# A change to a kernel

A Trainium2 kernel in raw Bass. Each change is traced through the code before it is run; then its result is given, and at the end why.

## The inputs

From the reference program:

~~~python
D_MODEL = 1024
BATCH = 1
SEQ = 512
DEPTH = 1
CHUNK = 64
EPS = 1e-6
GMLP_BLOCK = 128
GMLP_GROUPS = 4
GMLP_GROUP_DIM = 128
GMLP_WIDTH = GMLP_GROUPS * GMLP_GROUP_DIM
HG_HEADS = 8
HG_DK = 128
HG_DV = D_MODEL // HG_HEADS
HG_WIDTH = HG_HEADS * HG_DK
HG_VWIDTH = HG_HEADS * HG_DV
N_BRANCH = 2
D_FF = 4 * D_MODEL
IN_SPLITS = (GMLP_WIDTH, GMLP_WIDTH, HG_WIDTH, HG_WIDTH, HG_VWIDTH, HG_VWIDTH, D_MODEL, D_MODEL)
IN_COLS = sum(IN_SPLITS)
DEPTH_2 = 2
N_EVEN = (DEPTH_2 + 1) // 2
N_ODD = DEPTH_2 // 2
D_FF_2 = 2816
N_MOD = 9
ATT_HEADS = 4
ATT_QK_DIM = 64
ATT_V_DIM = 2 * ATT_QK_DIM
QK_COLS = ATT_HEADS * 2 * ATT_QK_DIM
ATT_WIDTH = ATT_HEADS * ATT_V_DIM
Q_BLOCK = 128
POOL_WINDOWS = (2, 4, 8, 16)
POOL_GROUPS = len(POOL_WINDOWS)
POOL_WIDTH = D_MODEL // 2
POOL_GROUP_DIM = POOL_WIDTH // POOL_GROUPS
AB_IN_WIDTH = 2 * QK_COLS + ATT_WIDTH + POOL_WIDTH
MIX_WIDTH = ATT_WIDTH + POOL_WIDTH
CONV_WIDTH = D_MODEL
CONV_K = 3
_drawn_inputs = setup_inputs
def setup_inputs(seed=0):
    out = dict(first_inputs(seed))
    for name, value in second_inputs(seed + 1).items():
        if name != "x":
            out[name + "_2"] = value
    return out
def setup_inputs(seed=0):
    import zlib
    import numpy as np
    out = dict(_drawn_inputs(seed))
    spreads = {}
    factors = {'gmlp_ln_g': 2.988,
     'gmlp_ln_b': 7.623,
     'hg_norm_g': 2.676,
     'qk_norm_g_2': 8.0,
     'lambda_q1_2': 64.0,
     'lambda_k1_2': 200.0,
     'lambda_q2_2': 4.299,
     'lambda_k2_2': 2.82,
     'subln_g_2': 2.913}
    for name, (base, spread) in spreads.items():
        noise = np.random.default_rng([zlib.crc32(name.encode()), seed]).standard_normal(out[name].shape)
        drawn = base * np.exp(spread * noise) if base else spread * noise
        out[name] = __import__('jax').numpy.asarray(drawn.astype(out[name].dtype))
    for name, factor in factors.items():
        out[name] = (out[name] * factor).astype(out[name].dtype)
    return out
~~~

## The kernel

This version passes the check below. Parts that the changes do not touch are left out, as marked.

~~~python
from contextlib import ExitStack
import concourse.bass as bass
from concourse import mybir
F32 = mybir.dt.float32
F32R = mybir.dt.float32r
I32 = mybir.dt.int32
U8 = mybir.dt.uint8
ALU = mybir.AluOpType
ACT = mybir.ActivationFunctionType
AX = mybir.AxisListType
ds = bass.ds
P = 128
# ... lines 13 to 20 left out
    def one(self, name):
        assert self.names[self.cursor % self.per] == name, (name, self.names[self.cursor % self.per])
        self.cursor += 1
        return 1
    def after(self, name, i=0):
        k = self.base + self.place[name] + 1
        return k + i * self.per if isinstance(i, int) else i * self.per + k
    def before(self, i=0):
# ... lines 29 to 37 left out
):
    _, S, D = x.shape
    DK = D // P
    NT = S // P
    PAN = 2 * P
    UNIT = DK * PAN
# ... lines 44 to 69 left out
    U_AB = U_ABO = U_C = U_CO = 0
    for l in range(2):
        for j in range(2):
            if j == 1:
                if l == 0:
                    U_AB, U_ABO, u = u, u + 8, u + 12
# ... lines 76 to 83 left out
    with ctx:
# ... lines 85 to 97 left out
        w_hi = sb("w_hi", [P, 2, UNIT], F32R)
        w_lo = sb("w_lo", [P, 2, UNIT], F32R)
# ... lines 100 to 106 left out
        ssq, rstd = stats[:, 0, :], stats[:, 1, :]
# ... lines 108 to 110 left out
        ones = sb("ones", [P, P], F32)
        half_ones = sb("half_ones", [P, P], F32)
        ident = sb("ident", [P, P], F32)
# ... lines 114 to 121 left out
        eps_col = sb("eps_col", [P, 1], F32)
# ... lines 123 to 127 left out
        ident_r = sb("ident_r", [P, P], F32R, cursor[0])
        causal_r = sb("causal_r", [P, P], F32R, cursor[0] + 4 * P)
# ... lines 130 to 137 left out
        b_hi = ar("b_hi", [P, DK, S], F32R, 48)
        b_lo = ar("b_lo", [P, DK, S], F32R, 64)
# ... lines 140 to 177 left out
        qk = ar("qk", [P, 8, S], F32, 0)
        vv = ar("vv", [P, NT, S], F32, 16)
        pu = ar("pu", [P, 4, S], F32, 24)
        pr = ar("pr", [P, 2, 2, S], F32, 32)
        wt = ar("wt", [P, 2, S], F32, 40)
# ... lines 183 to 187 left out
        po = ctx.enter_context(nc.psum_tensor("po", [P, 2, 2, S], F32))
        pm = ctx.enter_context(nc.psum_tensor("pm", [P, 4, S], F32))
        raw_landed = [sem("raw_landed0"), sem("raw_landed1")]
        hi_done = sem("weight_hi_act")
        lo_done = sem("weight_lo_dve")
        chunk_done = sem("chunk_done")
# ... lines 194 to 216 left out
        s_a_act, s_a_dve, s_a_pe = sem("at_act"), sem("at_dve"), sem("at_pe")
# ... lines 218 to 285 left out
        mods = Steps(s_mods, [f"{n}0{j}" for j in range(3) for n in ("gain", "gate")] + ["sub8", "pair"]
                     + [f"{n}1{j}" for j in range(3) for n in ("gain", "gate")])
        ffn_act, ffn_dve = {}, {}
        ba, bd = 0, 1
        for l in range(2):
            for j in range(2):
                for g, n in enumerate(GROUPS):
                    ffn_act[l, j, g] = Steps(s_w_act, ["hi"], reps=n // 2, base=ba)
# ... lines 294 to 314 stand in the diff
            names_p += [f"t{tile[k]}"]
            if i == 1:
# ... lines 317 to 333 stand in the diff
        names = []
        for g, w in enumerate(WIN):
            for m in range(w.bit_length() - 1):
                names += [f"pa{g}{m}", f"pb{g}{m}"]
            names += [f"pd{g}", f"pm{g}", f"pf{g}"]
        win_pool = Steps(s_win, names)
        at_act, at_dve, at_pe = Steps(s_a_act, names_a), Steps(s_a_dve, names_d), Steps(s_a_pe, names_p)
        cv_act = Steps(s_c_act, ["hi"], reps=PAIRS)
        cv_dve = Steps(s_c_dve, ["z"] + [f"{n}{it}{b}" for it in range(PAIRS) for n in ("y0", "y1", "y2", "lo")
# ... lines 343 to 359 left out
        def taken(eng, un, banks=2):
            s = un % 2
            eng.wait_ge(out_taken[s], un - s + 2 + banks)
# ... lines 363 to 369 left out
        def _(sp):
# ... lines 371 to 387 left out
            def load(slot, free, src):
                if free is not None:
                    sp.wait_ge(lo_done, free)
# ... lines 391 to 434 left out
            def load_heads(slot, un, h):
                sp.wait_ge(lo_done, 2 * un - 2)
# ... lines 437 to 463 left out
        def _(pool):
            pool.memset(ones[:, :], 1.0).then_inc(consts_ready, 1)
            pool.memset(half_ones[:, :], 0.0).then_inc(consts_ready, 1)
            pool.memset(ident[:, :], 0.0).then_inc(consts_ready, 1)
# ... lines 468 to 481 left out
            pool.memset(eps_col[:, :], EPS).then_inc(consts_ready, 1)
# ... lines 483 to 517 left out
        def _(pe):
            def product(slot, un, kc, hi, lo, wait_k=None, ks=None, between=None, wait_hi=None):
                pe.wait_ge(lo_done, at(un, 2, 1))
                pe.wait_ge(out_taken[slot], at(un, 1, 2 - slot))
                if wait_hi is not None:
                    for k in range(kc):
                        wait_hi(k)
                        if k == DK // 2:
                            pe.wait_ge(lo_done, at(un, 2, 2))
                        for b in range(2):
                            c = slice(k * PAN + b * P, k * PAN + (b + 1) * P)
                            pe.matmul(po[:, slot, b, :], w_hi[:, slot, c], hi[:, k, :], start=(k == 0), stop=False)
                            pe.matmul(po[:, slot, b, :], w_lo[:, slot, c], hi[:, k, :], start=False, stop=False)
                        wait_k(k)
                        for b in range(2):
                            c = slice(k * PAN + b * P, k * PAN + (b + 1) * P)
                            mm = pe.matmul(po[:, slot, b, :], w_hi[:, slot, c], lo[:, k, :],
                                           start=False, stop=(k == kc - 1))
                            if k == kc - 1:
                                mm.then_inc(chunk_done, 1)
                    return
                half_seen = False
                ks = ks or list(range(kc))
                order = [(k, b) for k in ks for b in range(2)]
                if wait_k is None:
                    order = [(k, b) for b in range(2) for k in ks]
                for k, b in order:
                    if between is not None and (k, b) == (ks[0], 1):
                        between()
                    if wait_k is not None and b == 0:
                        wait_k(k)
                    if k >= DK // 2 and not half_seen:
                        half_seen = True
                        pe.wait_ge(lo_done, at(un, 2, 2))
                    wh = w_hi[:, slot, k * PAN + b * P:k * PAN + (b + 1) * P]
                    wl = w_lo[:, slot, k * PAN + b * P:k * PAN + (b + 1) * P]
                    o = po[:, slot, b, :]
                    pe.matmul(o, wh, hi[:, k, :], start=(k == ks[0]), stop=False)
                    pe.matmul(o, wh, lo[:, k, :], start=False, stop=False)
                    mm = pe.matmul(o, wl, hi[:, k, :], start=False, stop=(k == ks[-1]))
                    if k == ks[-1]:
                        mm.then_inc(chunk_done, 1)
            def product_tokens(slot, un, wait_k=None, between=None):
# ... lines 561 to 563 left out
                for t in range(NT):
                    if between is not None and t == NT // 2:
                        between()
                    for k in range(DK):
# ... lines 568 to 572 left out
                        wh, wl = w_hi[:, slot, k * PAN:(k + 1) * PAN], w_lo[:, slot, k * PAN:(k + 1) * PAN]
# ... lines 574 to 578 left out
            def product_tail(slot, un, kc, hi, lo, name, wait_k=None):
                pe.wait_ge(lo_done, 2 * un + 1)
                pe.wait_ge(out_taken[slot], un + 2 - slot)
                for b, cols_ in ((0, slice(0, S)), (1, H[0]), (1, H[1])):
                    for k in range(kc):
# ... lines 584 to 587 left out
                        wh = w_hi[:, slot, k * PAN + b * P:k * PAN + (b + 1) * P]
                        wl = w_lo[:, slot, k * PAN + b * P:k * PAN + (b + 1) * P]
# ... lines 590 to 681 left out
            def sixteenth(slot, un, tokens, j):
# ... lines 683 to 685 left out
                if tokens:
                    o = po[:, slot, :, :].rearrange("p b (t n) -> p (b t) n", n=PAN)
                    t = j // 4
                    for k in range(2 * (j % 4), 2 * (j % 4) + 2):
                        ah, al = a_hi[:, k, t * P:(t + 1) * P], a_lo[:, k, t * P:(t + 1) * P]
                        wh, wl = w_hi[:, slot, k * PAN:(k + 1) * PAN], w_lo[:, slot, k * PAN:(k + 1) * PAN]
# ... lines 692 to 694 left out
                else:
                    b, k = divmod(j, DK)
                    wh = w_hi[:, slot, k * PAN + b * P:k * PAN + (b + 1) * P]
                    wl = w_lo[:, slot, k * PAN + b * P:k * PAN + (b + 1) * P]
# ... lines 699 to 702 left out
                if j % 8 == 7:
                    mm.then_inc(chunk_done, 1)
            product(0, U_HG, DK, a_hi, a_lo, normed("mix"), wait_hi=normed_hi("mix"))
# ... lines 706 to 708 left out
            def pair(p, tokens):
# ... lines 710 to 715 left out
                for n, v in enumerate([LV] + list(range(LV))):
# ... lines 717 to 724 left out
                    for t in range(2 * NT):
                        if v == LV:
                            ks, qs = kk[:, t * P:(t + 1) * P], qq[:, t * P:(t + 1) * P]
                        else:
                            ks, qs = kl[:, v % 2, t * P:(t + 1) * P], ql[:, v % 2, t * P // 2:(t + 1) * P // 2]
# ... lines 730 to 786 left out
            def down(u0, kc, wait_k, then=None):
                if then is None:
                    with pe.Fori(0, 2) as i:
                        for v in range(2):
                            product(v, i * 2 + u0 + v, kc, b_hi, b_lo, wait_k if v == 0 else None)
                    return
                for v in range(3):
                    product(v % 2, u0 + v, kc, b_hi, b_lo, wait_k if v == 0 else None)
# ... lines 795 to 818 left out
            def ffn(l, j):
# ... lines 820 to 823 left out
                for g, n in enumerate(GROUPS):
                    u0 = U_FFN[l, j, g]
                    if g == 0:
                        if name == "00":
                            product(0, u0, DK, a_hi, a_lo, normed(name), wait_hi=normed_hi(name))
# ... lines 829 to 831 left out
                    with pe.Fori(0 if g else 1, n // 2) as i:
                        product(0, i * 2 + u0, DK, a_hi, a_lo)
                        product(1, i * 2 + u0 + 1, DK, a_hi, a_lo)
# ... lines 835 to 838 left out
                    if name == "00" and g < 2:
                        modulation(FFG + g)
            ffn(0, 0)
            def head_sum(v):
                pe.wait_ge(s_a_act, at_act.after(f"sq{v}"))
                for b in range(2):
                    mm = pe.matmul(pm[:, 2 + b, :], half_ones[:, :], ev[:, v % 2, b * S:(b + 1) * S],
                                   start=True, stop=True)
# ... lines 847 to 857 stand in the diff
                pe.matmul(pm[:, 2 + g % 2, :], pool_m[:, g, :], pu[:, g, :], start=True, stop=True)\
                    .then_inc(s_a_pe, at_pe.one(f"pool{g}"))
            def outputs(n):
                h, i = TILES[n]
                pe.wait_ge(s_a_act, at_act.after(f"wt{h}{i}"))
                if i == 0 and h:
                    pe.wait_ge(s_a_dve, at_dve.after(f"y{h - 1}"))
                if n in (0, 8):
                    taken(pe, U_AB + (4 if n == 0 else 6))
                for j in range(i + 1):
                    mm = pe.matmul(po[:, 1, 1, i * P:(i + 1) * P], vv[:, j, h * P:(h + 1) * P],
                                   wt[:, n % 2, j * P:(j + 1) * P], start=(j == 0), stop=(j == i))
                mm.then_inc(s_a_pe, at_pe.one(f"o{h}{i}"))
            def output_sum(h):
# ... lines 872 to 878 stand in the diff
                b, k = divmod(j, DK)
                if j == 0:
                    pe.wait_ge(lo_done, 2 * un + 2)
                    taken(pe, un - 1)
                wh = w_hi[:, s, k * PAN + b * P:k * PAN + (b + 1) * P]
                wl = w_lo[:, s, k * PAN + b * P:k * PAN + (b + 1) * P]
                pe.matmul(po[:, 0, b, :], wh, a_hi[:, k, :], start=(k == 0), stop=False)
                pe.matmul(po[:, 0, b, :], wh, a_lo[:, k, :], start=False, stop=False)
                mm = pe.matmul(po[:, 0, b, :], wl, a_hi[:, k, :], start=False, stop=(k == DK - 1))
                if k == DK - 1:
                    mm.then_inc(chunk_done, 1)
            def values_step(un, j):
                s = un % 2
                t = j // 4
                if j == 0:
                    pe.wait_ge(lo_done, 2 * un + 2)
                    taken(pe, un - 1)
                o = po[:, 0, :, :].rearrange("p b (t n) -> p (b t) n", n=PAN)[:, t, :]
                for k in range(2 * (j % 4), 2 * (j % 4) + 2):
                    ah, al = a_hi[:, k, t * P:(t + 1) * P], a_lo[:, k, t * P:(t + 1) * P]
                    wh, wl = w_hi[:, s, k * PAN:(k + 1) * PAN], w_lo[:, s, k * PAN:(k + 1) * PAN]
# ... lines 900 to 902 left out
                if j % 8 == 7:
                    mm.then_inc(chunk_done, 1)
            OUT_ORDER = [4, 5, 6, 7, 0, 1, 2, 3]
            def mixed_step(j):
                k, b = OUT_ORDER[j // 2], j % 2
                s = U_ABO % 2
                if j == 0:
                    pe.wait_ge(lo_done, 2 * U_ABO + 2)
                    taken(pe, U_ABO - 1)
                if b == 0:
                    pe.wait_ge(s_a_dve, at_dve.after(f"pl{k - 4}" if k >= 4 else f"yl{k}"))
                wh = w_hi[:, s, k * PAN + b * P:k * PAN + (b + 1) * P]
                wl = w_lo[:, s, k * PAN + b * P:k * PAN + (b + 1) * P]
# ... lines 916 to 918 left out
                if j >= 14:
                    mm.then_inc(chunk_done, 1)
            def fill(j0, n):
                for j in range(j0, j0 + n):
                    if j < 16:
                        heads_step(U_AB + 5, j)
                    elif j < 32:
                        values_step(U_AB + 6, j - 16)
                    elif j < 48:
                        heads_step(U_AB + 7, j - 32)
                    else:
                        mixed_step(j - 48)
                return j0 + n
            def second_sum_and_scores():
                head_sum(1)
                scores(0)
            def first_sum():
                pe.wait_ge(s_mod, mod_dve.end)
                head_sum(0)
            first_products(U_AB, "01")
            modulation(2 * FFG - 1)
            product(0, U_AB + 2, DK, a_hi, a_lo)
            product(1, U_AB + 3, DK, a_hi, a_lo, between=first_sum)
            pe.wait_ge(s_a_act, at_act.after("ln0"))
            product_tokens(0, U_AB + 4, between=second_sum_and_scores)
# ... lines 944 to 963 stand in the diff
                if i:
                    outputs(k)
                if k == 0:
                    pe.wait_ge(s_a_act, at_act.after("ln1"))
                    pooled(0)
                    pooled(1)
                if k == 1:
                    for g in (2, 3):
                        pe.wait_ge(s_a_dve, at_dve.after(f"py{g - 2}"))
                        pooled(g)
                if k == 4:
                    pe.wait_ge(s_a_act, at_act.after("lno0"))
                    head_sum(2)
# ... lines 977 to 986 stand in the diff
            ffn(1, 0)
            first_products(U_C, "11")
            for m in range(2, 12):
                product(m % 2, U_C + m, DK, a_hi, a_lo)
            down(U_CO, DK, lambda k: pe.wait_ge(s_c_dve, cv_dve.after(f"lo{k // 2}0")), "12")
            ffn(1, 1)
            for t in range(NT):
                taken(pe, U_END - 1)
                taken(pe, U_END - 2)
                if t >= 2:
                    pe.wait_ge(s_o_dve, out_dve.after(f"c{t - 2}"))
                for k in range(DK):
                    mm = pe.transpose(pm[:, 2 * (t % 2) + k // 4, (k % 4) * P:(k % 4 + 1) * P],
                                      xT[:, k, t * P:(t + 1) * P], ident[:, :])
                mm.then_inc(s_o_pe, out_pe.one(f"t{t}"))
        @block.scalar
        def _(act):
            def done(un):
                act.wait_ge(chunk_done, at(un, 2, 2))
            def weight_hi(un, halves=(0, 1), s=0):
                for h in halves:
                    part = slice(h * UNIT // 2, (h + 1) * UNIT // 2)
                    if h == 0:
                        act.wait_ge(raw_landed[s], at(un - s, 8, 16))
                        if not (isinstance(un, int) and un < 2):
                            act.wait_ge(chunk_done, at(un, 2, -2))
                    act.activation(w_hi[:, s, part], w_raw[:, s, part], ACT.Copy).then_inc(hi_done, 1)
            def log_exp_table():
                act.preload_act_table_set("natural_log_exp_and_others")
            def norm_halves(name, u0):
# ... lines 1017 to 1026 left out
                def root(half):
                    act.wait_ge(s_n_act, na.after(f"ln{half}"))
                    c = H["ab".index(half)]
                    act.activation(rstd[:, c], rstd[:, c], ACT.Exp, scale=-0.5).then_inc(s_n_act, na.one(f"rstd{half}"))
# ... lines 1031 to 1061 left out
            def norm(name, u0=None):
# ... lines 1063 to 1083 left out
                act.activation(rstd[:, :], rstd[:, :], ACT.Exp, scale=-0.5).then_inc(s_n_act, na.one("rstd"))
# ... lines 1085 to 1117 left out
            def gate_step(p, step):
                if step == "e":
                    act.wait_ge(s_r_dve, fr_dve.after("a", p))
                    act.activation(ev[:, 1, :], ev[:, 1, :], ACT.Exp).then_inc(s_r_act, fr_act.one("e"))
# ... lines 1122 to 1171 left out
            def pair(p, more):
# ... lines 1173 to 1219 left out
                for h in range(2):
                    act.wait_ge(s_h_pe, hg_pe.after(f"x{h}", p))
                    act.activation(sc[:, h, :].rearrange("p (b n) -> p b n", b=2), pm[:, 2 * h:2 * h + 2, 0:384],
                                   ACT.Copy).then_inc(s_h_act, hg_act.one(f"sc{h}"))
# ... lines 1224 to 1235 left out
                act.activation(kl[:, 1, :], kl[:, 1, :], ACT.Exp, scale=-0.5).then_inc(s_h_act, hg_act.one("rso"))
# ... lines 1237 to 1240 left out
                act.wait_ge(s_h_dve, hg_dve.after("y2", p))
# ... lines 1242 to 1268 left out
            act.activation(mv[:, :, 1], mv[:, :, 1], ACT.Ln, bias=eps_col[:, :]).then_inc(s_g_act, gm_act.one("ln"))
            act.wait_ge(s_g_act, gm_act.after("ln"))
            act.activation(mv[:, :, 1], mv[:, :, 1], ACT.Exp, scale=-0.5).then_inc(s_g_act, gm_act.one("rs"))
            def branches(i, first=False):
                u0 = i * 4 + U_MIX
                for v in range(2):
# ... lines 1275 to 1283 left out
                    if first and v == 0:
                        for g in range(4):
                            act.wait_ge(s_g_dve, gm_dve.after(f"mu{g}"))
                            act.activation(d_hi[:, g, :], gy[:, g, :], ACT.Copy).then_inc(s_g_act, gm_act.one(f"d{g}"))
# ... lines 1288 to 1294 left out
            def hidden_group(g, last=False):
                for k in range(DK):
                    if k < 4:
# ... lines 1298 to 1303 left out
                        act.activation(b_hi[:, 2 * k:2 * k + 2, :].rearrange("p b n -> p (b n)"), hid[:, :],
                                       ACT.Copy).then_inc(s_f_act, ff_act.one(f"hi{k}"))
# ... lines 1306 to 1334 left out
            act.activation(ident_r[:, :], ident[:, :], ACT.Copy).then_inc(s_a_act, at_act.one("ir"))
            act.activation(causal_r[:, :], causal[:, :], ACT.Copy).then_inc(s_a_act, at_act.one("cr"))
            for v in range(2):
# ... lines 1338 to 1340 left out
                act.activation(pu[:, 2 * v:2 * v + 2, :].rearrange("p b n -> p (b n)"),
                               po[:, v, :, :].rearrange("p b n -> p (b n)"), ACT.Copy).then_inc(out_taken[v], 2)
                act.wait_ge(query_landed[v], 16)
                weight_hi(U_AB + 2 + v, s=v)
                if v == 0:
                    act.wait_ge(s_a_dve, at_dve.after("l1"))
                    act.activation(small[:, 2:4], small[:, 2:4], ACT.Exp).then_inc(s_a_act, at_act.one("lam"))
            def head_logs(v):
                act.wait_ge(s_a_pe, at_pe.after(f"n{v}"))
                act.activation(ev[:, v % 2, :], pm[:, 2:4, :].rearrange("p b n -> p (b n)"), ACT.Ln,
                               bias=eps_col[:, :], scale=1.0 / 64).then_inc(s_a_act, at_act.one(f"ln{v}"))
                act.wait_ge(s_a_act, at_act.after(f"ln{v}"))
                act.activation(ev[:, v % 2, :], ev[:, v % 2, :], ACT.Exp, scale=-0.5)\
                    .then_inc(s_a_act, at_act.one(f"rs{v}"))
            for v in range(2):
                done(U_AB + 2 + v)
                act.activation(ev[:, v, :], po[:, v, :, :].rearrange("p b n -> p (b n)"), ACT.Square)\
                    .then_inc(s_a_act, at_act.one(f"sq{v}"))
# ... lines 1359 to 1361 left out
                weight_hi(U_AB + v + 4, s=v)
            def tokens_taken(un, v):
                done(un)
                act.activation(vv[:, :, v * PAN:(v + 1) * PAN],
                               po[:, 0, :, :].rearrange("p b (t n) -> p (b t) n", n=PAN), ACT.Copy)\
                    .then_inc(out_taken[0], 2)
            def kept_squares(v):
                act.wait_ge(s_a_dve, at_dve.after(f"xc{v}"))
                act.activation(ev[:, v % 2, :].rearrange("p (two n) -> p two n", two=2),
                               qk[:, :, :].rearrange("p (two f) n -> p two f n", two=2)[:, :, v, :],
                               ACT.Square).then_inc(s_a_act, at_act.one(f"sq{v}"))
            def exps(n):
                h, i = TILES[n]
# ... lines 1375 to 1381 stand in the diff
            def output_squares(h):
                act.wait_ge(s_a_pe, at_pe.after(f"o{h}{NT - 1}"))
# ... lines 1384 to 1390 stand in the diff
            def output_hi(h):
                act.wait_ge(s_a_dve, at_dve.after(f"y{h}"))
                act.activation(b_hi[:, h, :], hid[:, 0:S], ACT.Copy).then_inc(s_a_act, at_act.one(f"yh{h}"))
            def pooled_hi(g):
                act.wait_ge(s_a_dve, at_dve.after(f"py{g}"))
                act.activation(b_hi[:, 4 + g, :], nt[:, g % 2, :], ACT.Copy).then_inc(s_a_act, at_act.one(f"ph{g}"))
# ... lines 1397 to 1411 stand in the diff
                    pooled_hi(2 * k - 2)
                    pooled_hi(2 * k - 1)
                if k == 3:
                    kept_squares(2)
                    act.wait_ge(query_landed[1], 48)
                    weight_hi(U_AB + 7, (0,), s=1)
                if k == 4:
                    weight_hi(U_AB + 7, (1,), s=1)
                if k == 5:
                    head_logs(2)
                    output_hi(0)
                    tokens_taken(U_AB + 6, 1)
                if k == 6:
                    weight_hi(U_ABO, (0,), s=0)
                if k == 7:
                    weight_hi(U_ABO, (1,), s=0)
                if k == 9:
# ... lines 1429 to 1438 stand in the diff
            output_logs(3)
            output_hi(3)
            ffn_out = ffn(0, 1, U_ABO)
            ffn_out = ffn(1, 0, ffn_out)
            norm("11", ffn_out)
            for it in range(PAIRS):
                u0 = U_C + 3 * it
                done(u0)
                act.activation(ev[:, it % 2, :], po[:, u0 % 2, :, :].rearrange("p b n -> p (b n)"), ACT.Copy)\
                    .then_inc(out_taken[u0 % 2], 2)
                weight_hi(u0 + 2, s=u0 % 2)
                weight_hi(u0 + 3, s=(u0 + 1) % 2)
                taken(act, u0 + 2)
                act.activation(b_hi[:, 2 * it:2 * it + 2, :].rearrange("p b n -> p (b n)"), hid[:, :], ACT.Copy)\
# ... lines 1453 to 1458 left out
        def _(dve):
            def done(un):
                dve.wait_ge(chunk_done, at(un, 2, 2))
            def weight_lo(un, halves=(0, 1), s=0):
                for h in halves:
                    part = slice(h * UNIT // 2, (h + 1) * UNIT // 2)
                    dve.wait_ge(hi_done, at(un, 2, h + 1))
                    dve.tensor_tensor(w_lo[:, s, part], w_raw[:, s, part], w_hi[:, s, part].bitcast(F32),
                                      ALU.subtract).then_inc(lo_done, 1)
# ... lines 1468 to 1514 left out
            def norm(name, u0=None):
# ... lines 1516 to 1520 left out
                dve.wait_ge(s_n_act, na.after("rstd"))
# ... lines 1522 to 1542 left out
            def residual(u0, gates=None, then=None, more=True, beside=None):
                for v in range(4):
# ... lines 1545 to 1555 left out
                    dve.wait_ge(chunk_done, 2 * (u0 + v) + 1)
                    gated(0).then_inc(out_taken[s], 1)
                    if v == 3 and then in TAIL:
# ... lines 1559 to 1561 left out
                        def rest():
                            dve.wait_ge(chunk_done, 2 * (u0 + 3) + 2)
# ... lines 1564 to 1566 left out
                    dve.wait_ge(chunk_done, 2 * (u0 + v) + 2)
# ... lines 1568 to 1972 left out
            ins.then_inc(s_a_dve, at_dve.one("inv"))
            dve.tensor_scalar(cols[:, C_QG:C_QG + 1], cols[:, C_QG:C_QG + 1], 0.125, None, ALU.mult)\
                .then_inc(s_a_dve, at_dve.one("qs"))
            dve.wait_ge(at_landed, 5 * 16)
            for m in range(2):
                if m:
                    dve.wait_ge(s_a_dve, at_dve.after("l0"))
                dve.tensor_tensor_reduce(lam_pr[:, :], lam_in[:, 2 * m, :], lam_in[:, 2 * m + 1, :], 1.0, 0.0,
                                         ALU.mult, ALU.add, small[:, 2 + m:3 + m])\
                    .then_inc(s_a_dve, at_dve.one(f"l{m}"))
            weight_lo(U_AB + 2, s=0)
            dve.wait_ge(s_a_act, at_act.after("lam"))
            dve.tensor_tensor(small[:, 4:5], small[:, 3:4], small[:, 2:3], ALU.subtract)\
                .then_inc(s_a_dve, at_dve.one("l2"))
            dve.wait_ge(s_a_dve, at_dve.after("l2"))
            dve.tensor_scalar(small[:, 4:5], small[:, 4:5], -LAM_INIT, None, ALU.add)\
                .then_inc(s_a_dve, at_dve.one("l3"))
# ... lines 1990 to 1992 left out
            for v in range(2):
                dve.wait_ge(s_a_act, at_act.after(f"rs{v}"))
# ... lines 1995 to 1999 left out
            def heads_kept(un, v):
                done(un)
                dve.tensor_copy(qk[:, :, :].rearrange("p (two f) n -> p two f n", two=2)[:, :, v, :], po[:, 0, :, :])\
                    .then_inc(s_a_dve, at_dve.one(f"xc{v}"))
                dve.wait_ge(s_a_dve, at_dve.after(f"xc{v}"))
                dve.sem_inc(out_taken[un % 2], 2)
            def heads_normed(v):
                dve.wait_ge(s_a_act, at_act.after(f"rs{v}"))
                for b in range(2):
                    c = 4 * b + v
                    dve.scalar_tensor_tensor(qk[:, c, :], qk[:, c, :], cols[:, C_QG + b:C_QG + b + 1],
                                             ev[:, v % 2, b * S:(b + 1) * S], ALU.mult, ALU.mult)\
                        .then_inc(s_a_dve, at_dve.one(f"{'qk'[b]}n{v}"))
# ... lines 2013 to 2019 stand in the diff
            def weights(n):
                h, i = TILES[n]
                N = (i + 1) * P
                sm = small[:, 12 + 2 * (n % 2):14 + 2 * (n % 2)]
                dve.wait_ge(s_a_act, at_act.after(f"e1{h}{i}"))
                dve.reciprocal(sm, sm).then_inc(s_a_dve, at_dve.one(f"rs{h}{i}"))
                dve.wait_ge(s_a_dve, at_dve.after(f"rs{h}{i}"))
                dve.tensor_scalar(pr[:, n % 2, 1, 0:N], pr[:, n % 2, 1, 0:N], sm[:, 1:2], small[:, 4:5],
                                  ALU.mult, ALU.mult).then_inc(s_a_dve, at_dve.one(f"p{h}{i}"))
                dve.wait_ge(s_a_dve, at_dve.after(f"p{h}{i}"))
                dve.scalar_tensor_tensor(pr[:, n % 2, 0, 0:N], pr[:, n % 2, 0, 0:N], sm[:, 0:1],
                                         pr[:, n % 2, 1, 0:N], ALU.mult, ALU.add)\
                    .then_inc(s_a_dve, at_dve.one(f"w{h}{i}"))
            def pooled_scaled(g):
                dve.wait_ge(s_a_pe, at_pe.after(f"pool{g}"))
                if g >= 2:
                    dve.wait_ge(s_a_dve, at_dve.after(f"pl{g - 2}"))
                dve.tensor_scalar(nt[:, g % 2, :], pm[:, 2 + g % 2, :], cols[:, C_PS + g:C_PS + g + 1], None, ALU.mult)\
                    .then_inc(s_a_dve, at_dve.one(f"py{g}"))
            def pooled_lo(g):
                dve.wait_ge(s_a_act, at_act.after(f"ph{g}"))
                dve.tensor_tensor(b_lo[:, 4 + g, :], nt[:, g % 2, :], b_hi[:, 4 + g, :].bitcast(F32), ALU.subtract)\
                    .then_inc(s_a_dve, at_dve.one(f"pl{g}"))
            def output_scaled(h):
                if h:
                    dve.wait_ge(s_a_dve, at_dve.after(f"yl{h - 1}"))
                dve.wait_ge(s_a_act, at_act.after(f"rso{h}"))
                dve.scalar_tensor_tensor(hid[:, 0:S], po[:, 1, 1, :], small[:, 5:6], rstd[:, :],
                                         ALU.mult, ALU.mult).then_inc(s_a_dve, at_dve.one(f"y{h}"))
            def output_lo(h):
                dve.wait_ge(s_a_act, at_act.after(f"yh{h}"))
# ... lines 2051 to 2061 stand in the diff
                    weight_lo(U_AB + 6, s=0)
                if k == 1:
                    for g in range(2):
                        pooled_scaled(g)
                    for g in range(2):
                        pooled_lo(g)
                if k == 2:
                    pooled_scaled(2)
                    pooled_scaled(3)
                    heads_kept(U_AB + 5, 2)
# ... lines 2072 to 2074 left out
                if k == 4:
                    weight_lo(U_AB + 7, (0,), s=1)
                if k == 5:
                    weight_lo(U_AB + 7, (1,), s=1)
                    heads_normed(2)
                    output_lo(0)
                if k == 7:
                    weight_lo(U_ABO, s=0)
                if k == 8:
# ... lines 2084 to 2095 stand in the diff
            residual(U_ABO, gate[:, 1, :], "02")
            ffn(0, 1, U_ABO)
            ffn(1, 0, U_FFN[0, 1, len(GROUPS) - 1] + GROUPS[-1])
            dve.memset(cv[:, :, 0:2], 0.0).then_inc(s_c_dve, cv_dve.one("z"))
            dve.wait_ge(s_c_dve, cv_dve.after("z"))
            for it in range(PAIRS):
                u0 = U_C + 3 * it
                weight_lo(u0 + 2, s=u0 % 2)
                done(u0 + 1)
                taken(dve, u0)
                dve.tensor_tensor(cv[:, :, 2:S + 2], ev[:, it % 2, :].rearrange("p (b n) -> p b n", b=2),
                                  po[:, (u0 + 1) % 2, :, :], ALU.mult).then_inc(out_taken[(u0 + 1) % 2], 2)
                taken(dve, u0 + 1)
# ... lines 2109 to 2120 left out
                dve.wait_ge(s_c_dve, cv_dve.after(f"y2{it}1"))
# ... lines 2122 to 2161 left out
~~~

## The check

Each version is built for the chip and then run in the instruction-level simulator with its race detector on. The run must end, and the outputs must be finite and agree with the reference within bounds. A version can fail by a data race, a semaphore race, a deadlock, NaN or inf, wrong values, a read of memory that it has not written, or a refusal by the build. The simulator fills memory that was never written with NaN and refuses most reads of bytes that still belong to an earlier tile. The race detector takes semaphore waits and drains, with what follows from them, as order. Queue order serves between TensorE's matmuls and transposes, except in the row-tile case below; on another engine it does not order a compute instruction's write after an earlier compute instruction's read, whatever the distance. It also counts as data races, when nothing orders them, two engines on one PSUM bank and 32-partition quadrant, reads included; two matmuls from different row tiles of one tiling mode into one bank and quadrant; and two Pool instructions in which different Q7 cores both read or both write the same 16 partitions, the cores being counted from each operand's start partition. A wait on an engine's compute instruction covers its earlier compute instructions. Most reads of SBUF or PSUM bytes last written under another tensor's name are refused, padding included.

## Change 1, to the kernel above

~~~diff
--- before.py
+++ after.py
@@ -294,21 +294,22 @@
                     ffn_dve[l, j, g] = Steps(s_w_dve, ["lo"], reps=n // 2, base=bd)
                     ba, bd = ffn_act[l, j, g].end, ffn_dve[l, j, g].end
         TILES = [(h, i) for h in range(4) for i in range(NT)]
+        def score_bank(n):
+            return 2 if n > PAIRED and n % 2 else 0
         N_T = len(TILES)
         tile = [f"{h}{i}" for h, i in TILES]
         FILL = [(3, 2), (3, 2), (3, 3), (3, 2), (3, 2), (3, 3), (3, 2), (3, 2), (3, 3),
-                (1, 1), (1, 1), (1, 0), (1, 1), (1, 0), (0, 0), (0, 0)]
+                (1, 1), (1, 1), (1, 1), (1, 1), (1, 1), (1, 0), (1, 0)]
+        PAIRED = 10
         names_a = ["ir", "cr", "lam", "sq0", "ln0", "rs0", "sq1", "ln1", "rs1", "e000", "e100"]
         names_d = ["inv", "qs", "l0", "l1", "l2", "l3", "mx00"]
         names_p = ["n0", "n1", "s00"]
-        for k in range(N_T):
+        for k in range(PAIRED):
             h, i = TILES[k]
             if i == 0 and h:
                 names_a += [f"sqo{h - 1}"]
-            names_a += [f"wt{tile[k]}"]
-            if k + 1 < N_T:
-                names_p += [f"s{tile[k + 1]}"]
-                names_a += [f"e0{tile[k + 1]}", f"e1{tile[k + 1]}"]
+            names_a += [f"wt{tile[k]}", f"e0{tile[k + 1]}", f"e1{tile[k + 1]}"]
+            names_p += [f"s{tile[k + 1]}"]
             if i == 0 and h:
                 names_p += [f"ss{h - 1}"]
                 names_a += [f"lno{h - 1}", f"rso{h - 1}"]
@@ -317,17 +318,21 @@
                 names_p += [f"o{tile[k - 1]}"]
             if i:
                 names_p += [f"o{tile[k]}"]
-            names_d += [f"{n}{tile[k]}" for n in ("rs", "p", "w")]
-            if k + 1 < N_T:
-                names_d += [f"mx{tile[k + 1]}"]
+            names_d += [f"{n}{tile[k]}" for n in ("rs", "p", "w")] + [f"mx{tile[k + 1]}"]
             if i == 0 and h:
                 names_d += [f"y{h - 1}"]
             names_p += {0: ["pool0", "pool1"], 1: ["pool2", "pool3"], 4: ["n2"], 9: ["n3"]}.get(k, [])
             names_a += {1: ["ph0", "ph1"], 2: ["ph2", "ph3"], 3: ["sq2"], 5: ["ln2", "rs2", "yh0"],
-                        9: ["sq3", "yh1", "ln3", "rs3"], 13: ["yh2"]}.get(k, [])
+                        9: ["sq3", "yh1", "ln3", "rs3"]}.get(k, [])
             names_d += {1: ["py0", "py1", "pl0", "pl1"], 2: ["py2", "py3", "xc2"], 3: ["pl2", "pl3"],
-                        5: ["qn2", "kn2", "yl0"], 8: ["xc3"], 9: ["yl1"], 10: ["qn3", "kn3"],
-                        13: ["yl2"]}.get(k, [])
+                        5: ["qn2", "kn2", "yl0"], 8: ["xc3"], 9: ["yl1"]}.get(k, [])
+        names_a += ["e023", "e123", "wt22", "e030", "e130", "wt23", "sqo2", "e031", "e131", "lno2", "rso2", "wt30",
+                    "e032", "e132", "wt31", "yh2", "e033", "e133", "wt32", "wt33"]
+        names_p += ["t22", "s23", "o22", "s30", "s31", "t23", "o23", "ss2", "t30", "s32", "s33", "t31", "o30", "o31",
+                    "t32", "o32", "t33", "o33"]
+        names_d += ["rs22", "p22", "w22", "mx23", "qn3", "kn3", "rs23", "p23", "w23", "mx30", "mx31",
+                    "rs30", "p30", "w30", "y2", "mx32", "rs31", "p31", "w31", "mx33", "rs32", "p32", "w32", "yl2",
+                    "rs33", "p33", "w33"]
         names_p += ["ss3"]
         names_a += ["sqo3", "lno3", "rso3", "yh3"]
         names_d += ["y3", "yl3"]
@@ -847,11 +852,12 @@
                 mm.then_inc(s_a_pe, at_pe.one(f"n{v}"))
             def scores(n):
                 h, i = TILES[n]
+                z = score_bank(n)
                 for r in range(2):
-                    pe.matmul(pm[:, r, 0:(i + 1) * P], qk[64 * r:64 * r + 64, h, i * P:(i + 1) * P],
+                    pe.matmul(pm[:, z + r, 0:(i + 1) * P], qk[64 * r:64 * r + 64, h, i * P:(i + 1) * P],
                               qk[64 * r:64 * r + 64, 4 + h, 0:(i + 1) * P], start=True, stop=False)
                 for r in range(2):
-                    mm = pe.matmul(pm[:, r, i * P:(i + 1) * P], ident_r[:, :], causal_r[:, :], start=False, stop=True)
+                    mm = pe.matmul(pm[:, z + r, i * P:(i + 1) * P], ident_r[:, :], causal_r[:, :], start=False, stop=True)
                 mm.then_inc(s_a_pe, at_pe.one(f"s{h}{i}"))
             def pooled(g):
                 pe.wait_ge(s_win, win_pool.after(f"pf{g}"))
@@ -872,7 +878,7 @@
                 pe.wait_ge(s_a_act, at_act.after(f"sqo{h}"))
                 if h == 0:
                     pe.wait_ge(s_a_dve, at_dve.after("py3"))
-                pe.matmul(pm[:, 2, :], ones[:, :], ssq[:, :], start=True, stop=True)\
+                pe.matmul(pm[:, 0 if h == 2 else 2, :], ones[:, :], ssq[:, :], start=True, stop=True)\
                     .then_inc(s_a_pe, at_pe.one(f"ss{h}"))
             def heads_step(un, j):
                 s = un % 2
@@ -944,20 +950,33 @@
             pe.wait_ge(at_landed, 5 * 16)
             taken(pe, U_AB + 3)
             at_fill = 0
-            for k in range(N_T):
+            def transposes(k):
                 h, i = TILES[k]
-                if k + 1 < N_T:
-                    pe.wait_ge(s_a_act, at_act.after(f"e1{tile[k]}"))
-                    if k + 1 in (8, 12):
-                        pe.wait_ge(s_a_dve, at_dve.after(f"kn{(k + 1) // 4}"))
-                    scores(k + 1)
+                pe.wait_ge(s_a_dve, at_dve.after(f"w{tile[k]}"))
+                for j in range(i + 1):
+                    mm = pe.transpose(po[:, 1, 0, j * P:(j + 1) * P], pr[:, k % 2, 0, j * P:(j + 1) * P], ident[:, :])
+                mm.then_inc(s_a_pe, at_pe.one(f"t{tile[k]}"))
+            def next_mixed(ks):
+                for k in ks:
+                    if k == 4:
+                        pe.wait_ge(lo_done, 2 * (U_ABO + 1) + 2)
+                        taken(pe, U_AB + 7)
+                    wh, wl = w_hi[:, 1, k * PAN:k * PAN + P], w_lo[:, 1, k * PAN:k * PAN + P]
+                    pe.matmul(po[:, 1, 0, :], wh, b_hi[:, k, :], start=(k == 4), stop=False)
+                    pe.matmul(po[:, 1, 0, :], wh, b_lo[:, k, :], start=False, stop=False)
+                    mm = pe.matmul(po[:, 1, 0, :], wl, b_hi[:, k, :], start=False, stop=(k == 3))
+                    if k == 3:
+                        mm.then_inc(chunk_done, 1)
+            for k in range(PAIRED):
+                h, i = TILES[k]
+                pe.wait_ge(s_a_act, at_act.after(f"e1{tile[k]}"))
+                if k + 1 == 8:
+                    pe.wait_ge(s_a_dve, at_dve.after("kn2"))
+                scores(k + 1)
                 at_fill = fill(at_fill, FILL[k][0])
                 if i == 0 and h:
                     output_sum(h - 1)
-                pe.wait_ge(s_a_dve, at_dve.after(f"w{h}{i}"))
-                for j in range(i + 1):
-                    mm = pe.transpose(po[:, 1, 0, j * P:(j + 1) * P], pr[:, k % 2, 0, j * P:(j + 1) * P], ident[:, :])
-                mm.then_inc(s_a_pe, at_pe.one(f"t{h}{i}"))
+                transposes(k)
                 at_fill = fill(at_fill, FILL[k][1])
                 if i == 1:
                     outputs(k - 1)
@@ -977,10 +996,51 @@
                 if k == 9:
                     pe.wait_ge(s_a_act, at_act.after("lno1"))
                     head_sum(3)
+            at_fill = fill(at_fill, FILL[10][0])
+            transposes(10)
+            at_fill = fill(at_fill, FILL[10][1])
+            pe.wait_ge(s_a_act, at_act.after("ln3"))
+            scores(11)
+            outputs(10)
+            pe.wait_ge(s_a_act, at_act.after("e122"))
+            pe.wait_ge(s_a_dve, at_dve.after("kn3"))
+            scores(12)
+            pe.wait_ge(s_a_act, at_act.after("e123"))
+            scores(13)
+            at_fill = fill(at_fill, FILL[11][0])
+            transposes(11)
+            at_fill = fill(at_fill, FILL[11][1])
+            outputs(11)
+            at_fill = fill(at_fill, FILL[12][0])
+            pe.wait_ge(s_a_act, at_act.after("e130"))
+            output_sum(2)
+            transposes(12)
+            at_fill = fill(at_fill, FILL[12][1])
+            pe.wait_ge(s_a_act, at_act.after("lno2"))
+            scores(14)
+            pe.wait_ge(s_a_act, at_act.after("e131"))
+            scores(15)
+            at_fill = fill(at_fill, FILL[13][0])
+            transposes(13)
+            at_fill = fill(at_fill, FILL[13][1])
+            outputs(12)
+            outputs(13)
+            for k in (14, 15):
+                at_fill = fill(at_fill, FILL[k][0])
+                transposes(k)
+                outputs(k)
             at_fill = fill(at_fill, 2)
+            next_mixed((4,))
             output_sum(3)
-            fill(at_fill, 64 - at_fill)
-            product(1, U_ABO + 1, DK, b_hi, b_lo)
+            next_mixed((5, 6, 7, 0, 1, 2))
+            fill(at_fill, 2)
+            next_mixed((3,))
+            for k in range(DK):
+                wh, wl = w_hi[:, 1, k * PAN + P:(k + 1) * PAN], w_lo[:, 1, k * PAN + P:(k + 1) * PAN]
+                pe.matmul(po[:, 1, 1, :], wh, b_hi[:, k, :], start=(k == 0), stop=False)
+                pe.matmul(po[:, 1, 1, :], wh, b_lo[:, k, :], start=False, stop=False)
+                mm = pe.matmul(po[:, 1, 1, :], wl, b_hi[:, k, :], start=False, stop=(k == DK - 1))
+            mm.then_inc(chunk_done, 1)
             product(0, U_ABO + 2, DK, b_hi, b_lo)
             product_tail(1, U_ABO + 3, DK, b_hi, b_lo, "02")
             ffn(0, 1)
@@ -1375,7 +1435,7 @@
                 N = (i + 1) * P
                 act.wait_ge(s_a_dve, at_dve.after(f"mx{h}{i}"))
                 for r in range(2):
-                    act.activation(pr[:, n % 2, r, 0:N], pm[:, r, 0:N], ACT.Exp,
+                    act.activation(pr[:, n % 2, r, 0:N], pm[:, score_bank(n) + r, 0:N], ACT.Exp,
                                    bias=small[:, 8 + 2 * (n % 2) + r:9 + 2 * (n % 2) + r],
                                    accum_out=small[:, 12 + 2 * (n % 2) + r:13 + 2 * (n % 2) + r])\
                         .then_inc(s_a_act, at_act.one(f"e{r}{h}{i}"))
@@ -1384,7 +1444,7 @@
                 act.activation(ssq[:, :], po[:, 1, 1, :], ACT.Square).then_inc(s_a_act, at_act.one(f"sqo{h}"))
             def output_logs(h):
                 act.wait_ge(s_a_pe, at_pe.after(f"ss{h}"))
-                act.activation(rstd[:, :], pm[:, 2, :], ACT.Ln, bias=eps_col[:, :], scale=1.0 / P)\
+                act.activation(rstd[:, :], pm[:, 0 if h == 2 else 2, :], ACT.Ln, bias=eps_col[:, :], scale=1.0 / P)\
                     .then_inc(s_a_act, at_act.one(f"lno{h}"))
                 act.wait_ge(s_a_act, at_act.after(f"lno{h}"))
                 act.activation(rstd[:, :], rstd[:, :], ACT.Exp, scale=-0.5).then_inc(s_a_act, at_act.one(f"rso{h}"))
@@ -1397,15 +1457,16 @@
             exps(0)
             tokens_taken(U_AB + 4, 0)
             weight_hi(U_AB + 6, s=0)
-            for k in range(N_T):
+            def weights_turned(k):
+                N = (TILES[k][1] + 1) * P
+                act.wait_ge(s_a_pe, at_pe.after(f"t{tile[k]}"))
+                act.activation(wt[:, k % 2, 0:N], po[:, 1, 0, 0:N], ACT.Copy).then_inc(s_a_act, at_act.one(f"wt{tile[k]}"))
+            for k in range(PAIRED):
                 h, i = TILES[k]
-                N = (i + 1) * P
                 if i == 0 and h:
                     output_squares(h - 1)
-                act.wait_ge(s_a_pe, at_pe.after(f"t{h}{i}"))
-                act.activation(wt[:, k % 2, 0:N], po[:, 1, 0, 0:N], ACT.Copy).then_inc(s_a_act, at_act.one(f"wt{h}{i}"))
-                if k + 1 < N_T:
-                    exps(k + 1)
+                weights_turned(k)
+                exps(k + 1)
                 if i == 0 and h:
                     output_logs(h - 1)
                 if k in (1, 2):
@@ -1429,10 +1490,17 @@
                     kept_squares(3)
                     output_hi(1)
                     head_logs(3)
-                if k == 10:
-                    weight_hi(U_ABO + 1, (0,), s=1)
-                if k == 11:
-                    weight_hi(U_ABO + 1, (1,), s=1)
+            for k in range(PAIRED, N_T):
+                if k == 12:
+                    output_squares(2)
+                if k + 1 < N_T:
+                    act.wait_ge(s_a_pe, at_pe.after(f"t{tile[k - 1]}"))
+                    exps(k + 1)
+                if k == 12:
+                    output_logs(2)
+                weights_turned(k)
+                if k in (10, 11):
+                    weight_hi(U_ABO + 1, (k - 10,), s=1)
                 if k == 13:
                     output_hi(2)
             output_squares(3)
@@ -2013,7 +2081,8 @@
             def maxima(n):
                 h, i = TILES[n]
                 N = (i + 1) * P
-                sc2 = pm[:, 0:2, 0:N]
+                z = score_bank(n)
+                sc2 = pm[:, z:z + 2, 0:N]
                 nb = small[:, 8 + 2 * (n % 2):10 + 2 * (n % 2)]
                 dve.wait_ge(s_a_pe, at_pe.after(f"s{h}{i}"))
                 dve.tensor_reduce(nb, sc2, AX.X, ALU.max, negate=True).then_inc(s_a_dve, at_dve.one(f"mx{h}{i}"))
@@ -2051,11 +2120,10 @@
                 dve.tensor_tensor(b_lo[:, h, :], hid[:, 0:S], b_hi[:, h, :].bitcast(F32), ALU.subtract)\
                     .then_inc(s_a_dve, at_dve.one(f"yl{h}"))
             maxima(0)
-            for k in range(N_T):
+            for k in range(PAIRED):
                 h, i = TILES[k]
                 weights(k)
-                if k + 1 < N_T:
-                    maxima(k + 1)
+                maxima(k + 1)
                 if i == 0 and h:
                     output_scaled(h - 1)
                 if k == 0:
@@ -2084,12 +2152,22 @@
                     heads_kept(U_AB + 7, 3)
                 if k == 9:
                     output_lo(1)
-                if k == 10:
-                    heads_normed(3)
-                if k == 12:
-                    weight_lo(U_ABO + 1, s=1)
-                if k == 13:
-                    output_lo(2)
+            weights(10)
+            maxima(11)
+            heads_normed(3)
+            weights(11)
+            maxima(12)
+            maxima(13)
+            weights(12)
+            weight_lo(U_ABO + 1, (0,), s=1)
+            output_scaled(2)
+            maxima(14)
+            weights(13)
+            maxima(15)
+            weight_lo(U_ABO + 1, (1,), s=1)
+            weights(14)
+            output_lo(2)
+            weights(15)
             output_scaled(3)
             output_lo(3)
             dve.wait_ge(s_mods, mods.end)
~~~

### Trace

1. Diff, in order.
- Step tables: `score_bank(n)` gives pm pair 2,3 for odd n above 10, otherwise pair 0,1. FILL has a new tail, `PAIRED = 10`, and the names for tiles 10 to 15 are listed by hand.
- PE `scores`: writes banks `z + r`.
- PE `output_sum`: h=2 goes to pm bank 0.
- PE main loop: cut to ten trips. `transposes` and `next_mixed` are new, followed by a straight-line tail and an unrolled unit U_ABO+1 on po[:,1].
- ACT `exps` and `output_logs`: follow the new banks.
- ACT loop: split. In the tail, `exps(k + 1)` comes ahead of `weights_turned(k)`.
- DVE `maxima`: follows the bank. The DVE loop is split, with a straight-line tail.

2. Do the name lists match issue order?
- TILES[9] is 21, [10] is 22, [11] is 23, [12] to [15] are 30 to 33. Trip 9 ends ACT with wt21, e022, e122 and then the k=9 extras.
- ACT tail: k=10 gives e023 e123 wt22. k=11 gives e030 e130 wt23. k=12 gives sqo2 e031 e131 lno2 rso2 wt30. k=13 gives e032 e132 wt31 yh2. k=14 gives e033 e133 wt32. k=15 gives wt33. This is the list.
- PE: t22 s23 o22 s30 s31 t23 o23 ss2 t30 s32 s33 t31 o30 o31 t32 o32 t33 o33. It matches.
- DVE: weights(10), mx23, qn3 kn3, weights(11), mx30 mx31, weights(12), y2, mx32, weights(13), mx33, weights(14), yl2, weights(15). It matches, so `one` raises no assert.

3. Does FILL still add up? Trips 0 to 8 give 5,5,6 three times, which is 48. Trips 9 to 13 give 2 each, reaching 58, and trips 14 and 15 give 1 each, reaching 60. Two fills of 2 reach 64. Unit U_AB+7 therefore ends within trip 8, which lets ACT's `weight_hi(U_ABO + 1, ...)` at k=10 pass its `chunk_done` wait.

4. pm banks.
- scores(11) writes banks 2,3 after `at_act.after("ln3")`, the last read of head_sum(3).
- scores(12) writes 0,1 after e122, which follows mx22. It also waits kn3.
- scores(13) writes 2,3 after e123.
- `output_sum(2)` writes bank 0 after e130, and e130 follows mx30.
- scores(14) follows lno2, which read bank 0. Bank 1 was last read before e130.
- scores(15) follows e131.
No two engines are left unordered on a pm bank.

5. pr and small.
- exps(11) waits t21, exps(12) t22, exps(13) t23, exps(14) t30 and exps(15) t31, through `at_pe.after(f"t{tile[k - 1]}")`. Each is the transpose that last read the same pr slot, and it follows that tile's w step, which read the sums.
- maxima(13) overwrites small[10:12], the bias of exps(11). weights(11) has already waited e123. maxima(14) and maxima(15) sit behind weights(12) and weights(13) in the same way.

6. Could the three queues lock? PE `outputs(10)` needs wt22. That needs e123, then mx23, then s23, and s23 was issued just before. `output_sum(2)` needs sqo2, hence o23, issued earlier. y2 needs rso2, then ss2; mx32 sits behind y2, but scores(14) needs only lno2. `outputs(12)` needs wt30 and y2, and both can arrive. No cycle appears.

7. po[:,1,0], the transposes' bank, written by PE and read by ACT's `weights_turned`. Each new transpose must follow the previous wt.
- transposes(10): `outputs(9)` waited wt21.
- transposes(11): `outputs(10)` waited wt22.
- transposes(12): `outputs(11)` waited wt23.
- transposes(13): the PE order is transposes(12), fill, wait lno2, scores(14), wait e131, scores(15), fill, transposes(13), fill, and only then `outputs(12)`, which carries the wait on wt30. Does anything earlier imply wt30?

8. Every wait PE makes between t30 and t31 is tried.
- `at_act.after("lno2")`: ACT trip 12 issues sqo2, e031, e131, lno2, rso2, wt30. lno2 is before wt30.
- `at_act.after("e131")` is earlier still.
- Fill index 55 is mixed step 7 (k=7, b=1), with no wait. Index 56 is step 8 (k=0), which waits yl0, from trip 5.
- `at_dve.after("w31")`: the DVE instructions up to w31 wait e130, hi_done for half 0 (ACT trip 10), yl1, rso2, s32 and e131. None comes after wt30. The latest ACT step among them is rso2, directly ahead of wt30.
So t31's writes have no ordering after wt30's read.

9. The overlap is real. transposes(12) has i=0, and `act.activation(wt[:, k % 2, 0:N], po[:, 1, 0, 0:N], ACT.Copy)` with k=12 reads po[:,1,0,0:128]. transposes(13) has i=1 and writes columns 0:256 of the same bank, j=0 landing on exactly the bytes wt30 reads. A wait on an engine's compute instruction covers its earlier compute instructions, not later ones. The Trainium skill's PSUM page says the hardware does not arbitrate when TensorE and ScalarE are on one bank and quadrant, and that they must be guarded by semaphores. In the loop part wt comes ahead of `exps(k + 1)`, so e1 of the next tile implied wt; the tail's flipped ACT order removes that implication.

10. Remaining places.
- transposes(14) follows `outputs(13)`, which waits wt31. transposes(15) follows `outputs(14)`, which waits wt32.
- po[:,1,1]: outputs(12) waits y2, which follows sqo2 and rso2.
- `next_mixed` starts after `outputs(15)` waited wt33. Its `taken(pe, U_AB + 7)` asks out_taken[1] >= U_AB+10, the value that `product(1, U_ABO + 1, ...)` asked for.
- Its b_hi and b_lo chunks 4 to 7, 0 to 2 and 3 follow mixed-step waits pl, yl0 to yl2 and yl3.
- chunk_done gets U_ABO's two increments ahead of U_ABO+1's two.
- The bank-1 loop overwrites po[:,1,1] after yl3, which implies y3.
- `weight_lo` by halves waits hi_done for each half.

11. Weighing: tables, locks, pm banks and the late unit all hold. One pair does not: ACT's wt30 read of po[:,1,0] against PE's t31 write, with no chain of printed waits between them. The gap does not depend on timing for a detector that follows semaphore order. Wrong values could follow only if the write really ran ahead. The forecast is a data race on that PSUM bank.

Verdict before the run: it fails with a data race (chance of passing: 5 in 100).

### Result

The version failed with a data race.

~~~text
PsumBankConflict: PSUM bank conflict (core 0): PE WRITE(po) and the earlier Activation READ(po) both use PSUM bank 2, partitions 0-31, and nothing orders them: the earlier instruction is Activation instruction #649 and engine PE is only synchronized with Activation instructions through #648.
Prior Instruction I-11335 : ACT Activation wait:S[at_pe]>=50 out=[dt.float32@wt_118_set:[[1024, 128], [1, 128]]] in=[dt.float32@po_set+1024:[[2048, 128], [1, 128]], 0, 1, 0] func=ActivationFunctionType.Copy  update:S[at_act]++1
Current Instruction I-5916 :  PE Matmult wait:S[at_dve]>=82 out=[dt.float32@po_set+1024:[[2048, 128], [1, 128]]] in=[dt.float32@ident_62_set:[[128, 128], [1, 128]], dt.float32@pr_117_set+1024:[[2048, 128], [1, 128]]] start_tensor_calc=True stop_tensor_calc=True is_transpose=True tile_size=(128, 128) tile_position=(0, 0) 
~~~

## Trying a fix

Steps 7 to 9 found this. Activation instruction #649 is wt30's copy out of `po[:, 1, 0, ...]`, bank 2 in the message; #648, as far as PE is synchronized, is rso2. The PE Matmult is `transposes(13)`, which therefore needs its own wait on wt30.

~~~diff
--- before.py
+++ after.py
@@ -1022,4 +1022,5 @@
             scores(15)
             at_fill = fill(at_fill, FILL[13][0])
+            pe.wait_ge(s_a_act, at_act.after("wt30"))
             transposes(13)
             at_fill = fill(at_fill, FILL[13][1])
~~~

The wait puts t31 after wt30's read, and the step tables stay as they are. wt30 needs t30, e031, lno2 and rso2, all of which rest on PE work issued earlier, so no cycle forms. Transposes 10, 11, 12, 14 and 15 already follow the preceding copy through `outputs`. What remains is a second fault that this one hid, perhaps in lines left out; the printed chains show none. Chance of passing: 90 in 100.

The patched version passed the check.

The run confirms that one wait on wt30 orders t31 after the copy, and shows no second fault; the patched version was not run on a chip. The patch cures the fault and keeps the change. It gives up only letting PE start `transposes(13)` before wt30 is done. "needs its own wait" is too strong: `outputs(12)`, moved ahead with "o30" moved before "t31" in `names_p`, would bring the same wait. No other printed place needs mending.

## Why change 1 failed

A wait on an engine's compute instruction covers its earlier compute instructions, never later ones; the check states this rule. Before the change, ACT issued each tile's `wt` ahead of `exps(k + 1)`, so any wait on the next tile's e1 covered that copy. PE made one ahead of `scores`, and `weights` made one ahead of its w step, which also protected the last tile.

A chip is exposed too: t31's columns 0:128 overwrite the bytes wt30 reads. Whether the timing overlaps was not run.

The trace in hindsight. The forecast was right. Steps 7 and 8 decided it: they tried the PE waits between t30 and t31 and found that none covers wt30. Recounting gives fill indices 54 and 55 around `transposes(12)` and 56 before `transposes(13)`, as used in step 8. One detail is false: step 4 says that bank 1 was last read before e130, but e130 itself reads bank 1 (`score_bank(12) + 1`). PE had waited on e130 ahead of `output_sum(2)`, so that step's conclusion stands. The patched version differs from the failing one only by the wait on wt30 and passes, which settles for the simulator the doubts closed in steps 4, 5, 6 and 10 about pm banks, pr slots, locks and the late unit.

To carry over. When a reordering on one engine puts a buffer's last read behind an instruction whose semaphore other engines used as cover, list every wait the next writer of that bank makes and check that one of them covers the read, such as a wait on the read itself, on a later compute instruction of its engine, or on a step of another engine that follows either.
